# A change to a kernel

A Trainium2 kernel in raw Bass. Each change is traced through the code before it is run; then its result is given, and at the end why.

## The inputs

From the reference program:

~~~python
D_MODEL = 1024
BATCH = 1
SEQ = 256
DEPTH = 2
D_MIX = D_MODEL
MLSTM_HEADS = 4
MLSTM_DQK = D_MODEL // 8
MLSTM_DV = D_MODEL // 8
MLSTM_WIDTH = MLSTM_HEADS * MLSTM_DV
CONV_WIDTH = D_MIX - MLSTM_WIDTH
CONV_K = 3
CHUNK = 64
N_GROUPS = 4
EXPERTS_PER_GROUP = 4
TOP_K = 2
D_EXPERT = D_MODEL // 2
ALPHA = (2 * DEPTH) ** 0.25
BETA = (8 * DEPTH) ** -0.25
LN_EPS = 1e-5
IN_SIZES = (MLSTM_HEADS * MLSTM_DQK, MLSTM_HEADS * MLSTM_DQK, MLSTM_WIDTH, MLSTM_WIDTH,
            MLSTM_HEADS, MLSTM_HEADS, CONV_WIDTH, CONV_WIDTH, CONV_WIDTH)
D_IN = sum(IN_SIZES)
kernel_name = 'hybrid_mlstm_shortconv_hiermoe_deepnorm_adaln'
_drawn_inputs = setup_inputs
def setup_inputs(seed: int = 0) -> dict:
    key = jax.random.key(seed)
    ks = jax.random.split(key, 24)
    nrm = jax.random.normal
    H = MLSTM_HEADS
    G, E, F = N_GROUPS, EXPERTS_PER_GROUP, D_EXPERT
    x = nrm(ks[0], (BATCH, SEQ, D_MODEL), jnp.float32)
    c = nrm(ks[1], (BATCH, D_MODEL), jnp.float32)
    w_ada = nrm(ks[2], (DEPTH, D_MODEL, 6 * D_MODEL)) * (0.2 * D_MODEL ** -0.5)
    b_ada = 0.02 * nrm(ks[3], (DEPTH, 6 * D_MODEL))
    w_in = nrm(ks[4], (DEPTH, D_MODEL, D_IN)) * D_MODEL ** -0.5
    b_i = 0.1 * nrm(ks[5], (DEPTH, H))
    b_f = jnp.linspace(3.0, 6.0, H)[None, :] + 0.1 * nrm(ks[6], (DEPTH, H))
    b_gates = jnp.concatenate([b_i, b_f], axis=-1)
    mh_norm_w = 1.0 + 0.02 * nrm(ks[7], (DEPTH, MLSTM_WIDTH))
    w_conv = nrm(ks[8], (DEPTH, CONV_K, CONV_WIDTH)) * CONV_K ** -0.5
    w_out = nrm(ks[9], (DEPTH, D_MIX, D_MODEL)) * (BETA * D_MIX ** -0.5)
    ln1_g = 1.0 + 0.02 * nrm(ks[10], (DEPTH, D_MODEL))
    ln1_b = 0.02 * nrm(ks[11], (DEPTH, D_MODEL))
    w_grp = nrm(ks[12], (DEPTH, D_MODEL, G)) * D_MODEL ** -0.5
    b_grp = 0.01 * nrm(ks[13], (DEPTH, G))
    w_router = nrm(ks[14], (DEPTH, D_MODEL, G * E)) * D_MODEL ** -0.5
    b_router = 0.01 * nrm(ks[15], (DEPTH, G * E))
    w_gate = nrm(ks[16], (DEPTH, G, E, D_MODEL, F)) * D_MODEL ** -0.5
    w_up = nrm(ks[17], (DEPTH, G, E, D_MODEL, F)) * D_MODEL ** -0.5
    w_down = nrm(ks[18], (DEPTH, G, E, F, D_MODEL)) * (BETA * F ** -0.5)
    ln2_g = 1.0 + 0.02 * nrm(ks[19], (DEPTH, D_MODEL))
    ln2_b = 0.02 * nrm(ks[20], (DEPTH, D_MODEL))
    return {'x': x, 'c': c, 'w_ada': w_ada, 'b_ada': b_ada, 'w_in': w_in, 'b_gates': b_gates,
            'mh_norm_w': mh_norm_w, 'w_conv': w_conv, 'w_out': w_out, 'ln1_g': ln1_g,
            'ln1_b': ln1_b, 'w_grp': w_grp, 'b_grp': b_grp, 'w_router': w_router,
            'b_router': b_router, 'w_gate': w_gate, 'w_up': w_up, 'w_down': w_down,
            'ln2_g': ln2_g, 'ln2_b': ln2_b}
def setup_inputs(seed=0):
    import zlib
    import numpy as np
    out = dict(_drawn_inputs(seed))
    spreads = {}
    factors = {'mh_norm_w': 8.0, 'b_grp': 23.018, 'b_router': 20.486}
    for name, (base, spread) in spreads.items():
        noise = np.random.default_rng([zlib.crc32(name.encode()), seed]).standard_normal(out[name].shape)
        drawn = base * np.exp(spread * noise) if base else spread * noise
        out[name] = jnp.asarray(drawn.astype(out[name].dtype))
    for name, factor in factors.items():
        out[name] = (out[name] * factor).astype(out[name].dtype)
    return out
~~~

## The kernel

This version passes the check below. Parts that the changes do not touch are left out, as marked.

~~~python
from contextlib import ExitStack
import concourse.bass as bass
from concourse import mybir
ACT = mybir.ActivationFunctionType
ALU = mybir.AluOpType
AX = mybir.AxisListType
F32 = mybir.dt.float32
BF16 = mybir.dt.bfloat16
I32 = mybir.dt.int32
P = 128
HEADS = 4
EPS = 1e-5
CAP = 64
MASKED = -1e30
def trunk_kernel(nc, x, c, w_ada, b_ada, w_in, b_gates, mh_norm_w, w_conv, w_out, ln1_g, ln1_b,
                 w_grp, b_grp, w_router, b_router, w_gate, w_up, w_down, ln2_g, ln2_b, out):
    _, SEQ, D = x.shape
    DEPTH = w_in.shape[0]
    G, E, _, F = w_gate.shape[1:]
    T = SEQ // P
    KC = D // P
    FC = F // P
    DK = D // 8
    WM = HEADS * DK
    CH = WM // P
    EXPERTS = G * E
    PAIRS = EXPERTS // 2
# ... lines 28 to 32 left out
    RING = 6
    COLS = 512
    ADA1, PROJ, ADA2, WOUT, ADA3, MOE = 0, 4, 11, 15, 17, 21
# ... lines 36 to 43 left out
    with ctx:
# ... lines 45 to 48 left out
        bank = [ctx.enter_context(nc.psum_tensor(f"bank{i}", [P, COLS], F32)) for i in range(8)]
        ring = [sb(f"ring{i}", [P, KC, COLS]) for i in range(RING)]
        w_gates_sb = sb("w_gates_sb", [P, DEPTH, KC, 8])
        w_route_sb = sb("w_route_sb", [P, DEPTH, KC, G + EXPERTS])
        ident = sb("ident", [P, P])
        causal = sb("causal", [P, 3 * P])
        before = sb("before", [P, P])
# ... lines 56 to 65 left out
        b_route_col = sb("b_route_col", [G + EXPERTS, DEPTH])
# ... lines 67 to 73 left out
        mod = sb("mod", [P, 4, KC])
        part = sb("part", [P, 2, COLS])
        X = sb("X", [P, T, D])
        uT = sb("uT", [P, KC, SEQ])
        qT = sb("qT", [P, HEADS, SEQ])
# ... lines 79 to 87 left out
        hb = sb("hb", [P, T, WM])
# ... lines 89 to 107 left out
        tmp = sb("tmp", [P, COLS])
        logT = sb("logT", [G + EXPERTS, SEQ])
        logit = sb("logit", [P, T, G + EXPERTS])
        gmax = sb("gmax", [P, T, 1])
        grp1 = sb("grp1", [P, T, G])
        ew = sb("ew", [P, T, G, E])
# ... lines 114 to 121 left out
        dif = sb("dif", [P, T, G + 1])
        dexp = sb("dexp", [P, T, G + 1])
        wsum = sb("wsum", [P, T, 3])
        both = sb("both", [P, T, E])
        wboth = sb("wboth", [P, T, E])
        comb = sb("comb", [P, T, EXPERTS])
        mask = sb("mask", [P, T, EXPERTS])
        pos = sb("pos", [P, T, EXPERTS])
        pmax = sb("pmax", [P, 1])
        pall = sb("pall", [1, 1])
# ... lines 132 to 142 stand in the diff
        cols_landed = sem("cols_landed")
        small_landed = [sem(f"small_landed{l}") for l in range(DEPTH)]
        route_landed = sem("route_landed")
# ... lines 146 to 166 left out
        class ExpertSems:
            def __init__(self, tag):
# ... lines 169 to 171 left out
                self.xg_act = sem(f"xg_act{tag}")
                self.xg_dve = sem(f"xg_dve{tag}")
                self.gate = sem(f"gate_done{tag}")
                self.up = sem(f"up_done{tag}")
# ... lines 176 to 180 left out
                self.cTc = sem(f"combineT_copied{tag}")
                self.down = sem(f"down_done{tag}")
                self.dn_act = sem(f"down_act{tag}")
                self.dn_dve = sem(f"down_dve{tag}")
                self.added = sem(f"pair_added{tag}")
        main = ExpertSems("")
        over = [ExpertSems(f"_over{l}") for l in range(DEPTH)]
        over_landed = [[sem(f"over_landed{l}_{j}") for j in range(6)] for l in range(DEPTH)]
# ... lines 189 to 199 left out
        def slot(l, u):
            return (l * UNITS + u) % RING
        def arrived(eng, l, u, more=0):
            eng.wait_ge(landed[slot(l, u)], 16 * ((l * UNITS + u) // RING + 1) + 16 * more)
        def blocks_before(u):
            return [4, 8, 10, 12, 16, 20, 24][u]
        def released(eng, l, u):
            if u in ADA_UNIT:
                eng.wait_ge(ada_sum, 12 * l + ADA_UNIT.index(u) + 1)
            elif u < ADA2:
                eng.wait_ge(proj_done, NBLK * l + blocks_before(u - PROJ))
            elif u < MOE:
                eng.wait_ge(mix_done, 4 * l + 2 * (u - WOUT) + 2)
            else:
                pair, j = divmod(u - MOE, 6)
                expert_released(eng, PAIRS * l + pair, j)
        def expert_released(eng, n, j):
            if j < 4:
                eng.wait_ge((main.gate, main.up)[j // 2], 2 * n + j % 2 + 1)
            else:
                eng.wait_ge(main.down, 3 * n + 2 * (j % 2) + 1)
        def expert_dma(eng, l, p, j, s, signal):
            first = l * EXPERTS + 2 * p
            both = slice(first, first + 2) if isinstance(first, int) else bass.ds(first, 2)
            src = (wg_all, wu_all, wd_all)[j // 2][:, both, j % 2, :]
            dst = ring[s][:, :, :].rearrange("p (e r) n -> p e (r n)", e=2)
            eng.dma_start(dst, src).then_inc(signal, 16)
        def rows_of(c):
            return slice(c // 4 * COLS + c % 4, (c // 4 + 1) * COLS, 4)
        def load_gates(eng, l):
            eng.dma_start(b_gates_col[:, l:l + 1], b_gates[l].rearrange("(k a) -> k a", a=1)).then_inc(small_landed[l], 16)
            eng.dma_start(w_gates_sb[:, l, :, :], w_in[l].rearrange("(k p) n -> p k n", p=P)[:, :, COL_GATES:COL_GATES + 8]).then_inc(small_landed[l], 16)
        block = ctx.enter_context(nc.Block())
        @block.sync
        def _(sp):
            sp.dma_start(c_rows, c.rearrange("a (k p) -> (a k) p", p=P)).then_inc(c_landed, 16)
            for l in range(DEPTH):
                sp.dma_start(b_ada_rows[:, l, :], b_ada[l].rearrange("(k p) -> k p", p=P)).then_inc(cols_landed, 16)
                sp.dma_start(w_conv_rows[:, l, :], w_conv[l].rearrange("k (c p) -> (k c) p", p=P)).then_inc(cols_landed, 16)
                sp.dma_start(b_moe_rows[:, l, :], b_ada[l, 3 * D:5 * D].rearrange("(r n) -> r n", n=COLS)).then_inc(cols_landed, 16)
            for l in range(DEPTH):
                for u in range(MOE):
                    if l == 0 and u == PROJ:
                        for t in range(T):
                            sp.dma_start(X[:, t, :], x[0, t * P:(t + 1) * P, :]).then_inc(x_landed, 16)
                    if l * UNITS + u >= RING:
# ... lines 246 to 257 stand in the diff
                with sp.If(more != 0):
                    sp.wait_ge(main.down, 3 * PAIRS * (l + 1))
                    with sp.Fori(0, ROUNDS - 1) as r:
                        with sp.Fori(0, PAIRS) as p:
                            for j in range(6):
                                sp.wait_ge(over[l].down, 3 * (r * PAIRS + p))
                                expert_dma(sp, l, p, j, slot(l, MOE + j), over_landed[l][j])
                    sp.wait_ge(over[l].down, 3 * (ROUNDS - 1) * PAIRS)
            for t in range(T):
                sp.wait_ge(x_ready, 2 * T * (DEPTH - 1) + T + t + 1)
                sp.dma_start(out[0, t * P:(t + 1) * P, :], X[:, t, :]).then_inc(stored, 16)
            sp.wait_ge(stored, 16 * T)
        @block.gpsimd
        def _(pool):
# ... lines 272 to 274 left out
            def load_rows(l, which):
                g, b = ((ln1_g, ln1_b), (ln2_g, ln2_b))[which]
                gt = (2, 5)[which]
                pool.dma_start(gate_row[:, which, :], b_ada[l, gt * D:(gt + 1) * D].partition_broadcast(P)).then_inc(rows_landed, 16)
                pool.dma_start(ln_g[:, which, :], g[l].partition_broadcast(P)).then_inc(rows_landed, 16)
# ... lines 280 to 285 stand in the diff
            pool.memset(before[:, :], 1.0).then_inc(const_step, 1)
            pool.memset(ones[:, :], 1.0).then_inc(const_step, 1)
            pool.memset(pick_i[:, :], 0.0).then_inc(const_step, 1)
# ... lines 289 to 304 left out
            pool.iota(slots[:, :], pattern=[[1, CAP]], base=0, channel_multiplier=0,
                      allow_small_or_imprecise_dtypes=True).then_inc(const_step, 1)
            pool.iota(prefer[:, :], pattern=[[-1, G]], base=G, channel_multiplier=0,
# ... lines 308 to 310 left out
            for l in range(DEPTH):
                if l:
                    pool.wait_ge(x_ready, 2 * T * l)
# ... lines 314 to 319 stand in the diff
                n = 12 * l + i
                if i >= 2:
                    pe.wait_ge(ada_part, n - 1)
                arrived(pe, l, ADA_UNIT[i])
                w = ring[slot(l, ADA_UNIT[i])]
                for kc in range(KC):
# ... lines 326 to 329 left out
            def ada_extract(l, i):
# ... lines 331 to 333 left out
                else:
                    for q in range(4):
                        cols = slice(q, COLS, 4) if i >= 4 else slice(q * P, (q + 1) * P)
# ... lines 337 to 339 left out
            def ada_units(l, first, n):
                for i in range(first, first + n):
                    ada_unit(l, i)
                    if i > first:
                        ada_extract(l, i - 1)
                ada_extract(l, first + n - 1)
            def transpose_x(ready, value, step, cols):
                for t in range(T):
                    pe.wait_ge(ready, value + t * step)
                    for kc in range(KC):
# ... lines 350 to 359 left out
            def proj_channels(l, u, b0):
                arrived(pe, l, PROJ + u)
                w = ring[slot(l, PROJ + u)]
                for q in range(4):
                    wait_block(l, b0 + q)
                    for kc in range(KC):
                        last = pe.matmul(bank[4 + (b0 + q) % 4][:, 0:SEQ], w[:, kc, q * P:(q + 1) * P],
                                         uT[:, kc, :], start=(kc == 0), stop=(kc == KC - 1))
                    last.then_inc(proj_done, 1)
            def proj_tokens(l, u, b0):
                arrived(pe, l, PROJ + u)
                w = ring[slot(l, PROJ + u)]
                for t in range(T):
                    wait_block(l, b0 + t)
                    for kc in range(KC):
                        last = pe.matmul(bank[4 + (b0 + t) % 4][:, :], uT[:, kc, t * P:(t + 1) * P],
                                         w[:, kc, :], start=(kc == 0), stop=(kc == KC - 1))
# ... lines 377 to 382 stand in the diff
                                         X[:, t, rows_of(kc)], disp[b][:, t, :],
# ... lines 384 to 395 stand in the diff
            def hidden_T(S, n):
                pe.wait_ge(S.hh, n + 1)
                for f in range(FC):
                    last = pe.transpose(bank[6][:, f * P:(f + 1) * P], hh[:, f // 2 * SEQ + f % 2:(f // 2 + 1) * SEQ:2],
                                        ident[:, :])
                last.then_inc(S.hT, 1)
            def combine_T(S, n, b):
                pe.wait_ge(S.dispw, n + 1)
                for t in range(T):
                    last = pe.transpose(bank[7][:, t * P:(t + 1) * P], dispw[b][:, t, :], ident[:, :])
                last.then_inc(S.cT, 1)
            def down(S, n, s, here):
                def part_of(h, half):
                    for i in range(2):
                        f = 2 * h + i
                        for j in range(2):
                            last = pe.matmul(bank[6 + half][CAP * j:CAP * (j + 1), :], hhT[:, f, CAP * j:CAP * (j + 1)],
                                             ring[s[h]][:, 4 * j + 2 * i + half, :],
                                             start=(f == 0), stop=(f == FC - 1), tile_position=(0, CAP * j))
                    return last
                pe.wait_ge(S.hTc, n + 1)
                here(0)
                part_of(0, 0)
                pe.wait_ge(S.cTc, n + 1)
                part_of(0, 1).then_inc(S.down, 1)
# ... lines 421 to 455 stand in the diff
            pe.wait_ge(cols_landed, 16 * 3 * DEPTH)
            for i in range(DEPTH):
                pe.transpose(bank[7][:, 64 * i:64 * i + NMOD], b_ada_rows[:, i, :], ident[0:NMOD, 0:NMOD])
# ... lines 459 to 464 left out
            for l in range(DEPTH):
# ... lines 466 to 473 left out
                for kc in range(KC):
                    last = pe.matmul(bank[3][0:8, 0:SEQ], w_gates_sb[:, l, kc, :], uT[:, kc, :],
                                     start=(kc == 0), stop=(kc == KC - 1))
# ... lines 477 to 522 left out
                for half in range(2):
                    arrived(pe, l, WOUT + half)
                    w = ring[slot(l, WOUT + half)]
                    for t in range(T):
                        for kc in range(KC):
                            last = pe.matmul(bank[2 * t + half][:, :], mixT[:, kc, t * P:(t + 1) * P], w[:, kc, :],
                                             start=(kc == 0), stop=(kc == KC - 1))
# ... lines 530 to 534 left out
                pe.wait_ge(route_landed, 16 * 6 * DEPTH)
                for kc in range(KC):
                    last = pe.matmul(bank[6][0:G + EXPERTS, 0:SEQ], w_route_sb[:, l, kc, :], uT[:, kc, :],
                                     start=(kc == 0), stop=(kc == KC - 1))
                last.then_inc(logT_done, 1)
                for b in range(4):
                    pe.matmul(bank[b][:, :], zeros[:, 0:P], zeros[:, :], start=True, stop=False, skip_group_check=True)
                pe.wait_ge(logT_copied, l + 1)
                for t in range(T):
                    last = pe.transpose(bank[6][:, 32 * t:32 * t + G + EXPERTS], logT[:, t * P:(t + 1) * P],
                                        ident[0:G + EXPERTS, 0:G + EXPERTS])
# ... lines 546 to 549 left out
                pe.matmul(bank[6][:, 0:EXPERTS], before[:, :], mask[:, 0, :], start=True, stop=True)
                pe.matmul(bank[6][:, EXPERTS:2 * EXPERTS], ones[:, :], mask[:, 0, :], start=True, stop=False)
                pe.matmul(bank[6][:, EXPERTS:2 * EXPERTS], before[:, :], mask[:, 1, :],
                          start=False, stop=True).then_inc(pos_done, 1)
                ada_extract(l, GATE2)
                ada_extract(l, GATE2 + 1)
                gather(main, PAIRS * l, 0)
# ... lines 557 to 568 stand in the diff
                    s = [slot(l, MOE + j) for j in range(6)]
                    with pe.Fori(0, ROUNDS - 1) as r:
                        with pe.Fori(0, PAIRS) as p:
                            n = r * PAIRS + p
                            gather(S, n, 0)
# ... lines 574 to 585 stand in the diff
        def _(act):
            steps = [0]
            def link(ins):
                steps[0] += 1
                ins.then_inc(act_step, 1)
                act.wait_ge(act_step, steps[0])
            def ada_copies(l, first, n):
                for i in range(first, first + n):
# ... lines 594 to 597 left out
            def modulate(l, which):
                for kc in (2, 3, 6, 7):
                    act.wait_ge(xT_ready, 8 * l + 4 * which + kc // 2 + 1)
                    act.activation(uT[:, kc, :], bank[kc // 2][:, (kc % 2) * SEQ:(kc % 2 + 1) * SEQ], ACT.Identity,
                                   bias=mod[:, 2 * which, kc:kc + 1], scale=mod[:, 2 * which + 1, kc:kc + 1]).then_inc(uT_act, 1)
            def rsqrt(first, n, ready, value, done):
                act.wait_ge(ready, value)
                link(act.activation(lnv[:, first:first + n], var[:, first:first + n], ACT.Ln))
# ... lines 606 to 615 stand in the diff
                act.wait_ge(S.gate, 2 * n + 2)
                act.wait_ge(S.hh, n)
                act.activation(sg, bank[4][:, :], ACT.Silu).then_inc(S.sg, 1)
            def copies(S, n):
                act.wait_ge(S.hT, n + 1)
                act.activation(hb[:, 0, :], bank[6][:, :], ACT.Copy).then_inc(S.hTc, 1)
                act.wait_ge(S.down, 3 * n + 2)
                act.activation(dn[:, 0:COLS], bank[6][:, :], ACT.Copy).then_inc(S.dn_act, 1)
            load_gates(act, 0)
            act.wait_ge(cT_ready, 1)
            for kc in range(KC):
                last = act.activation(cond[:, kc, :], bank[6][:, 256 + kc:257 + kc].to_broadcast([P, 32]), ACT.Silu)
            last.then_inc(cond_ready, 1)
# ... lines 629 to 645 stand in the diff
                link(act.activation(gate_ln, gate_neg, ACT.Exp))
                act.activation(gate_ln, gate_ln, ACT.Ln, bias=1.0).then_inc(ln_ready, 1)
                for b in range(8):
                    act.wait_ge(proj_done, NBLK * l + b + 1)
                    act.activation((qT, kT)[b // 4][:, b % 4, :], bank[4 + b % 4][:, 0:SEQ], ACT.Copy).then_inc(proj_act, 1)
# ... lines 651 to 677 left out
                ada_copies(l, 9, 1)
                act.wait_ge(mod_ready, 2 * l + 2)
                modulate(l, 1)
# ... lines 681 to 703 stand in the diff
                    if l + 1 < DEPTH:
                        ada_copies(l + 1, t, 1)
                    ln_rsqrt(l, 1, t)
        @block.vector
        def _(dve):
# ... lines 709 to 713 left out
            def modulate(l, which):
                for kc in (0, 1, 4, 5):
                    dve.wait_ge(xT_ready, 8 * l + 4 * which + kc // 2 + 1)
                    dve.tensor_scalar(uT[:, kc, :], bank[kc // 2][:, (kc % 2) * SEQ:(kc % 2 + 1) * SEQ],
                                      mod[:, 2 * which + 1, kc:kc + 1], mod[:, 2 * which, kc:kc + 1],
                                      ALU.mult, ALU.add).then_inc(uT_dve, 1)
            def newton(first, n, ready, value):
                dve.wait_ge(ready, value)
                link(dve.tensor_tensor(nt[:, first:first + n], rstd[:, first:first + n], rstd[:, first:first + n], ALU.mult))
                link(dve.tensor_tensor(nt[:, first:first + n], nt[:, first:first + n], var[:, first:first + n], ALU.mult))
                link(dve.tensor_scalar(nt[:, first:first + n], nt[:, first:first + n], -0.5, 1.5, ALU.mult, ALU.add))
                link(dve.tensor_tensor(rstd[:, first:first + n], rstd[:, first:first + n], nt[:, first:first + n], ALU.mult))
            def gate_rows(l, which, i0):
                for half in range(2):
                    dve.wait_ge(ada_ext, 12 * l + i0 + half + 1)
                    cols = slice(half * COLS, (half + 1) * COLS)
                    dve.scalar_tensor_tensor(out=gate_row[:, which, cols], in0=bank[4 + half][:, :], scalar=1.0,
                                             in1=gate_row[:, which, cols], op0=ALU.add, op1=ALU.add).then_inc(gate_row_ready, 1)
            def shift_scale(l):
                dve.wait_ge(ada_ext, 12 * l + 10)
                dve.tensor_tensor(mod[:, 2, :], bank[6][:, 2 * KC:3 * KC], b_ada_col[:, l, 3 * KC:4 * KC], ALU.add)
                dve.scalar_tensor_tensor(out=mod[:, 3, :], in0=bank[6][:, 4 * KC:5 * KC], scalar=1.0,
                                         in1=b_ada_col[:, l, 4 * KC:5 * KC], op0=ALU.add, op1=ALU.add).then_inc(mod_ready, 1)
            def residual_norm(l, which, between=None):
                def add(t, half):
                    if which == 0:
                        dve.wait_ge(mix_done, 4 * l + 2 * half + t + 1)
                    elif half == 0 and t == 0:
                        dve.wait_ge(y_done, l + 1)
                    cols = slice(half * COLS, (half + 1) * COLS)
                    link(dve.tensor_tensor(tmp[:, :], bank[2 * t + half][:, :], gate_row[:, which, cols], ALU.mult))
                    link(dve.scalar_tensor_tensor(out=X[:, t, cols], in0=X[:, t, cols], scalar=ALPHA,
                                                  in1=tmp[:, :], op0=ALU.mult, op1=ALU.add))
                    link(dve.bn_stats(stats[:, t, half, :], X[:, t, cols]))
                def moments(t):
                    link(dve.bn_aggr(mv[:, t, :], stats[:, t, :, :].rearrange("p a b -> p (a b)")))
                    dve.tensor_scalar(var[:, t:t + 1], mv[:, t, 1:2], EPS, None, ALU.add).then_inc(var_ready, 1)
                def centre(t):
                    link(dve.scalar_tensor_tensor(out=X[:, t, :], in0=X[:, t, :], scalar=mv[:, t, 0:1],
                                                  in1=ln_g[:, which, :], op0=ALU.subtract, op1=ALU.mult))
                def finish(t):
                    newton(t, 1, rs_ready, T * (2 * l + which) + t + 1)
                    dve.scalar_tensor_tensor(out=X[:, t, :], in0=X[:, t, :], scalar=rstd[:, t:t + 1],
                                             in1=ln_b[:, which, :], op0=ALU.mult, op1=ALU.add).then_inc(x_ready, 1)
                add(0, 0)
                if which == 0:
# ... lines 760 to 774 stand in the diff
                    between()
                    dve.wait_ge(mod_ready, 2 * l + 2)
            def first_of(value, biggest, chosen):
# ... lines 778 to 781 left out
            def halves(e0):
                for j in range(2):
                    e = e0 + j
                    yield slice(CAP * j, CAP * (j + 1)), slice(e, e + 1) if isinstance(e, int) else bass.ds(e, 1)
            def build_disp(S, e0, b):
                for half, e in halves(e0):
                    for t in range(T):
                        last = dve.tensor_scalar(disp[b][:, t, half], slots[:, :], pos[:, t, e], None, ALU.is_equal)
                last.then_inc(S.disp, 1)
            def build_dispw(S, e0, b):
                for half, e in halves(e0):
                    for t in range(T):
                        last = dve.tensor_scalar(dispw[b][:, t, half], slots[:, :], pos[:, t, e], comb[:, t, e],
                                                 ALU.is_equal, ALU.mult)
                last.then_inc(S.dispw, 1)
# ... lines 797 to 806 stand in the diff
                dve.wait_ge(S.sg, n + 1)
# ... lines 808 to 816 stand in the diff
            dve.memset(zeros[:, :], 0.0)
            dve.memset(v_ext[:, :, :, DK:DK + 1], 1.0)
            dve.memset(zT[:, :, 0:2], 0.0)
# ... lines 820 to 825 left out
            for l in range(DEPTH):
                if l == 0:
                    dve.wait_ge(cols_ready, 1)
                    for i in range(DEPTH):
                        dve.tensor_copy(b_ada_col[:, i, 0:3 * KC], bank[7][:, 64 * i:64 * i + 3 * KC])
                        dve.tensor_copy(b_ada_col[:, i, 3 * KC:5 * KC].rearrange("p (r k) -> p r k", k=4),
# ... lines 832 to 836 left out
                dve.tensor_tensor(mod[:, 0, :], bank[6][:, 0:KC], b_ada_col[:, l, 0:KC], ALU.add)
                last = dve.scalar_tensor_tensor(out=mod[:, 1, :], in0=bank[6][:, KC:2 * KC], scalar=1.0,
                                                in1=b_ada_col[:, l, KC:2 * KC], op0=ALU.add, op1=ALU.add)
# ... lines 840 to 844 left out
                link(dve.tensor_scalar(gate_pre, bank[3][0:8, 0:SEQ], b_gates_col[:, l:l + 1], None, ALU.add))
# ... lines 846 to 868 left out
                for h in range(HEADS):
# ... lines 870 to 872 left out
                    dve.scalar_tensor_tensor(out=expo[:, h, SEQ:SEQ + P], in0=g[:, P:SEQ], scalar=a_col[:, 1, h:h + 1],
                                             in1=causal[:, SEQ:SEQ + P], op0=ALU.add, op1=ALU.add).then_inc(arg_ready, 1)
# ... lines 875 to 903 left out
                dve.tensor_scalar(var[:, :], mv_h[:, :, 1], EPS, None, ALU.add).then_inc(hvar_ready, 1)
# ... lines 905 to 917 left out
                dve.tensor_tensor(hb[:, :, :], hb[:, :, :], o_sig[:, :, :], ALU.mult).then_inc(h_ready, 1)
# ... lines 919 to 933 left out
                dve.wait_ge(route_landed, 16 * 6 * DEPTH)
                dve.tensor_scalar(logT[:, :], bank[6][0:G + EXPERTS, 0:SEQ], b_route_col[:, l:l + 1], None,
                                  ALU.add).then_inc(logT_copied, 1)
# ... lines 937 to 944 left out
                link(dve.tensor_reduce(sel[:, :, :], ew[:, :, :, :].rearrange("p t g e -> p t e g"), AX.X, ALU.add))
                link(dve.tensor_reduce(m1[:, :, :], sel[:, :, :], AX.X, ALU.max))
                first_of(sel[:, :, :], m1[:, :, :], top1[:, :, :])
                link(dve.scalar_tensor_tensor(out=sel2[:, :, :], in0=top1[:, :, :], scalar=MASKED, in1=sel[:, :, :],
                                              op0=ALU.mult, op1=ALU.add))
                link(dve.tensor_reduce(m2[:, :, :], sel2[:, :, :], AX.X, ALU.max))
                dve.tensor_tensor(dif[:, :, G:G + 1], m2[:, :, :], m1[:, :, :], ALU.subtract).then_inc(dif_ready, 1)
                first_of(sel2[:, :, :], m2[:, :, :], top2[:, :, :])
                link(dve.tensor_tensor(both[:, :, :], top1[:, :, :], top2[:, :, :], ALU.add))
                dve.tensor_tensor(mask[:, :, :].rearrange("p t (g e) -> p t g e", g=G),
                                  both[:, :, :].unsqueeze(2).to_broadcast([P, T, G, E]),
                                  grp1[:, :, :].unsqueeze(3).to_broadcast([P, T, G, E]), ALU.mult).then_inc(mask_ready, 1)
                dve.wait_ge(pos_done, l + 1)
                link(dve.scalar_tensor_tensor(out=pos[:, :, :], in0=bank[6][:, 0:2 * EXPERTS].rearrange("p (t e) -> p t e", t=T),
                                              scalar=1.0, in1=mask[:, :, :], op0=ALU.add, op1=ALU.mult))
                link(dve.tensor_scalar(pos[:, :, :], pos[:, :, :], -1.0, None, ALU.add))
                dve.tensor_reduce(pmax[:, :], pos[:, :, :].rearrange("p t e -> p (t e)"), AX.X, ALU.max).then_inc(pmax_ready, 1)
                build_disp(main, 0, 0)
                gate_rows(l, 1, GATE2)
                dve.wait_ge(dexp_ready, l + 1)
                dve.tensor_reduce(wsum[:, :, 0:1], dexp[:, :, 0:G], AX.X, ALU.add)
                link(dve.tensor_scalar(wsum[:, :, 1:2], dexp[:, :, G:G + 1], 1.0, None, ALU.add))
                link(dve.tensor_tensor(wsum[:, :, 0:1], wsum[:, :, 0:1], wsum[:, :, 1:2], ALU.mult))
                link(dve.reciprocal(wsum[:, :, 0:1], wsum[:, :, 0:1]))
                link(dve.tensor_tensor(wboth[:, :, :], top2[:, :, :], dexp[:, :, G:G + 1].to_broadcast([P, T, E]), ALU.mult))
                link(dve.tensor_tensor(wboth[:, :, :], wboth[:, :, :], top1[:, :, :], ALU.add))
                link(dve.tensor_tensor(wboth[:, :, :], wboth[:, :, :], wsum[:, :, 0:1].to_broadcast([P, T, E]), ALU.mult))
                link(dve.tensor_tensor(comb[:, :, :].rearrange("p t (g e) -> p t g e", g=G),
# ... lines 973 to 999 stand in the diff
                    with dve.Fori(0, ROUNDS - 1) as r:
                        dve.wait_ge(S.disp, r * PAIRS)
                        dve.tensor_scalar(pos[:, :, :], pos[:, :, :], -float(CAP), None, ALU.add).then_inc(S.added, 1)
                        dve.wait_ge(S.added, (r + 1) * (PAIRS + 1) - PAIRS)
                        dve.memset(scm[:, :, :], 0.0)
                        with dve.Fori(0, PAIRS) as p:
# ... lines 1006 to 1014 stand in the diff
_INS = ['x', 'c', 'w_ada', 'b_ada', 'w_in', 'b_gates', 'mh_norm_w', 'w_conv', 'w_out', 'ln1_g', 'ln1_b',
        'w_grp', 'b_grp', 'w_router', 'b_router', 'w_gate', 'w_up', 'w_down', 'ln2_g', 'ln2_b']
def kernel(**inputs):
# ... lines 1018 to 1031 left out
~~~

## The check

Each version is built for the chip and then run in the instruction-level simulator with its race detector on. The run must end, and the outputs must be finite and agree with the reference within bounds. A version can fail by a data race, a semaphore race, a deadlock, NaN or inf, wrong values, a read of memory that it has not written, or a refusal by the build. The simulator fills memory that was never written with NaN and refuses most reads of bytes that still belong to an earlier tile. The race detector takes semaphore waits and drains, with what follows from them, as order. Queue order serves between TensorE's matmuls and transposes, except in the row-tile case below; on another engine it does not order a compute instruction's write after an earlier compute instruction's read, whatever the distance. It also counts as data races, when nothing orders them, two engines on one PSUM bank and 32-partition quadrant, reads included; two matmuls from different row tiles of one tiling mode into one bank and quadrant; and two Pool instructions in which different Q7 cores both read or both write the same 16 partitions, the cores being counted from each operand's start partition. A wait on an engine's compute instruction covers its earlier compute instructions. Most reads of SBUF or PSUM bytes last written under another tensor's name are refused, padding included.

## Change 1, to the kernel above

~~~diff
--- before.py
+++ after.py
@@ -132,11 +132,12 @@
         flag = sb("flag", [1, DEPTH], I32)
         disp = [ccT[:, i, :].rearrange("p (t s) -> p t s", t=T) for i in range(2)]
         dispw = [ccT[:, 2 + i, :].rearrange("p (t s) -> p t s", t=T) for i in range(2)]
-        xg = qT[:, :, :].rearrange("p h s -> p (h s)").rearrange("p (k s) -> p k s", k=KC)
+        xg = [buf.rearrange("p h s -> p (h s)").rearrange("p (k s) -> p k s", k=KC)
+              for buf in (qT[:, :, :], uT[:, 0:4, :])]
         dn = kT[:, :, :].rearrange("p h s -> p (h s)")
         sg, hh = o_sig[:, 0, :], o_sig[:, 1, :]
         hhT = hb[:, 0, :].rearrange("p (f s) -> p f s", f=FC)
-        combT = hb[:, 1, 0:SEQ]
+        combT = [hb[:, 1, i * SEQ:(i + 1) * SEQ] for i in range(2)]
         landed = [sem(f"landed{i}") for i in range(RING)]
         x_landed = sem("x_landed")
         c_landed = sem("c_landed")
@@ -246,12 +247,9 @@
                         prev = (l, u - RING) if u >= RING else (l - 1, UNITS + u - RING)
                         released(sp, *prev)
                     sp.dma_start(ring[slot(l, u)][:, :, :], unit_source(l, u)).then_inc(landed[slot(l, u)], 16)
-                for j in range(6):
-                    released(sp, l, MOE + j - RING)
-                    expert_dma(sp, l, 0, j, slot(l, MOE + j), landed[slot(l, MOE + j)])
-                with sp.Fori(1, PAIRS) as p:
+                for p in range(PAIRS):
                     for j in range(6):
-                        expert_released(sp, PAIRS * l + p - 1, j)
+                        released(sp, l, MOE + 6 * p + j - RING)
                         expert_dma(sp, l, p, j, slot(l, MOE + j), landed[slot(l, MOE + j)])
                 sp.wait_ge(flag_ready, l + 1)
                 more = sp.value_load(flag[0:1, l:l + 1])
@@ -280,6 +278,14 @@
                 pool.dma_start(ln_b[:, which, :], b[l].partition_broadcast(P)).then_inc(rows_landed, 16)
                 if which == 0:
                     pool.dma_start(mh_w[:, :], mh_norm_w[l].partition_broadcast(P)).then_inc(rows_landed, 16)
+            def load_route(i):
+                pool.dma_start(b_route_col[0:G, i:i + 1], b_grp[i].rearrange("(k a) -> k a", a=1)).then_inc(route_landed, 16)
+                pool.dma_start(b_route_col[G:G + EXPERTS, i:i + 1], b_router[i].rearrange("(k a) -> k a", a=1)).then_inc(route_landed, 16)
+                for h in range(2):
+                    pool.dma_start(w_route_sb[:, i, 4 * h:4 * h + 4, 0:G],
+                                   w_grp[i].rearrange("(h p j) n -> p h j n", p=P, j=4)[:, h, :, :]).then_inc(route_landed, 16)
+                    pool.dma_start(w_route_sb[:, i, 4 * h:4 * h + 4, G:G + EXPERTS],
+                                   w_router[i].rearrange("(h p j) n -> p h j n", p=P, j=4)[:, h, :, :]).then_inc(route_landed, 16)
             pool.memset(ident[:, :], 0.0).then_inc(const_step, 1)
             pool.memset(partials[:, :], 0.0).then_inc(const_step, 1)
             pool.memset(causal[:, :], 0.0).then_inc(const_step, 1)
@@ -314,6 +320,11 @@
                 arrived(pool, l, PROJ + 1)
                 load_rows(l, 0)
                 load_rows(l, 1)
+                if l == 0:
+                    for i in range(DEPTH):
+                        load_route(i)
+                    for i in range(1, DEPTH):
+                        load_gates(pool, i)
         @block.tensor
         def _(pe):
             def ada_unit(l, i):
@@ -377,6 +388,9 @@
                     last.then_inc(proj_done, 1)
             def gather(S, n, b):
                 pe.wait_ge(S.disp, n + 1)
+                if S is main and n % PAIRS:
+                    pe.wait_ge(S.dn_act, n - 1)
+                    pe.wait_ge(S.dn_dve, n - 1)
                 for kc in range(KC):
                     for t in range(T):
                         last = pe.matmul(bank[6 + kc // 4][:, (kc % 4) * P:(kc % 4 + 1) * P],
@@ -384,12 +398,12 @@
                                          start=(t == 0), stop=(t == T - 1))
                     if kc % 4 == 3:
                         last.then_inc(S.gath, 1)
-            def gate_up(bk, s, here, done):
+            def gate_up(bk, b, s, here, done):
                 for h in range(2):
                     here(h)
                     for k in range(4):
                         for j in range(2):
-                            last = pe.matmul(bank[bk][CAP * j:CAP * (j + 1), :], xg[:, 4 * h + k, CAP * j:CAP * (j + 1)],
+                            last = pe.matmul(bank[bk][CAP * j:CAP * (j + 1), :], xg[b][:, 4 * h + k, CAP * j:CAP * (j + 1)],
                                              ring[s[h]][:, 4 * j + k, :], start=(h == 0 and k == 0),
                                              stop=(h == 1 and k == 3), tile_position=(0, CAP * j))
                     last.then_inc(done, 1)
@@ -421,35 +435,37 @@
                 here(1)
                 part_of(1, 0).then_inc(S.down, 1)
                 part_of(1, 1).then_inc(S.down, 1)
-            def combine(S, n):
-                pe.wait_ge(S.cTc, n + 1)
-                for half in range(2):
-                    pe.wait_ge((S.dn_act, S.dn_dve)[half], n + 1)
-                    for t in range(T):
-                        last = pe.matmul(bank[2 * t + half][:, :], combT[:, t * P:(t + 1) * P],
-                                         dn[:, half * COLS:(half + 1) * COLS], start=False, stop=False,
-                                         skip_group_check=True)
-                last.then_inc(S.added, 1)
-            def pair(l, p, b, first=False, final=False):
-                n = PAIRS * l + p
-                turn = p
+            def combine(S, n, b, half):
+                if half == 0:
+                    pe.wait_ge(S.cTc, n + 1)
+                pe.wait_ge((S.dn_act, S.dn_dve)[half], n + 1)
+                for t in range(T):
+                    last = pe.matmul(bank[2 * t + half][:, :], combT[b][:, t * P:(t + 1) * P],
+                                     dn[:, half * COLS:(half + 1) * COLS], start=False, stop=False,
+                                     skip_group_check=True)
+                if half:
+                    last.then_inc(S.added, 1)
+            def pair(l, p):
+                n, b = PAIRS * l + p, p % 2
                 s = [slot(l, MOE + j) for j in range(6)]
                 pe.wait_ge(main.xg_act, n + 1)
                 pe.wait_ge(main.xg_dve, n + 1)
-                gate_up(4, s[0:2], lambda i: arrived(pe, l, MOE + i, turn), main.gate)
-                if first:
+                gate_up(4, b, s[0:2], lambda i: arrived(pe, l, MOE + i, p), main.gate)
+                if p + 1 < PAIRS:
+                    gather(main, n + 1, 1 - b)
+                if p == 0:
                     pe.wait_ge(flag_ready, l + 1)
-                else:
-                    combine(main, n - 1)
-                gate_up(5, s[2:4], lambda i: arrived(pe, l, MOE + 2 + i, turn), main.up)
-                if not final:
-                    gather(main, n + 1, 1 - b)
+                gate_up(5, b, s[2:4], lambda i: arrived(pe, l, MOE + 2 + i, p), main.up)
+                if p:
+                    combine(main, n - 1, 1 - b, 0)
+                if p + 1 < PAIRS:
                     pe.wait_ge(main.xg_act, n + 2)
-                hidden_T(main, n)
-                if not final:
                     pe.wait_ge(main.xg_dve, n + 2)
                 combine_T(main, n, b)
-                down(main, n, s[4:6], lambda i: arrived(pe, l, MOE + 4 + i, turn))
+                hidden_T(main, n)
+                if p:
+                    combine(main, n - 1, 1 - b, 1)
+                down(main, n, s[4:6], lambda i: arrived(pe, l, MOE + 4 + i, p))
             pe.wait_ge(consts, 1)
             pe.wait_ge(c_landed, 16)
             pe.transpose(bank[6][:, 256:256 + KC], c_rows, ident[0:KC, 0:KC]).then_inc(cT_ready, 1)
@@ -557,12 +573,10 @@
                 pe.wait_ge(gate_row_ready, 4 * l + 4)
                 pe.wait_ge(pmax_ready, l + 1)
                 pe.transpose(bank[5][0:1, 0:P], pmax[:, :], ident[:, :]).then_inc(pmaxT_done, 1)
-                pair(l, 0, 0, first=True)
-                with pe.Fori(0, (PAIRS - 2) // 2) as i:
-                    pair(l, 2 * i + 1, 1)
-                    pair(l, 2 * i + 2, 0)
-                pair(l, PAIRS - 1, 1, final=True)
-                combine(main, PAIRS * (l + 1) - 1)
+                for p in range(PAIRS):
+                    pair(l, p)
+                for half in range(2):
+                    combine(main, PAIRS * (l + 1) - 1, (PAIRS - 1) % 2, half)
                 more = pe.value_load(flag[0:1, l:l + 1])
                 with pe.If(more != 0):
                     S = over[l]
@@ -574,12 +588,13 @@
                             pe.wait_ge(S.xg_act, n + 1)
                             pe.wait_ge(S.xg_dve, n + 1)
                             here = lambda j: pe.wait_ge(over_landed[l][j], 16 * n + 16)
-                            gate_up(4, s[0:2], lambda i: here(i), S.gate)
-                            gate_up(5, s[2:4], lambda i: here(2 + i), S.up)
+                            gate_up(4, 0, s[0:2], lambda i: here(i), S.gate)
+                            gate_up(5, 0, s[2:4], lambda i: here(2 + i), S.up)
                             hidden_T(S, n)
                             combine_T(S, n, 0)
                             down(S, n, s[4:6], lambda i: here(4 + i))
-                            combine(S, n)
+                            combine(S, n, 0, 0)
+                            combine(S, n, 0, 1)
                 pe.matmul(bank[0][:, :], zeros[:, 0:P], zeros[:, :], start=False, stop=True,
                           skip_group_check=True).then_inc(y_done, 1)
         @block.scalar
@@ -606,10 +621,10 @@
                 act.activation(rstd[:, first:first + n], lnv[:, first:first + n], ACT.Exp, scale=-0.5).then_inc(done, 1)
             def ln_rsqrt(l, which, t):
                 rsqrt(t, 1, var_ready, T * (2 * l + which) + t + 1, rs_ready)
-            def xg_half(S, n):
+            def xg_half(S, n, b):
                 act.wait_ge(S.gath, 2 * n + 1)
                 for kc in range(4):
-                    last = act.activation(xg[:, kc, :], bank[6][:, kc * P:(kc + 1) * P], ACT.Identity,
+                    last = act.activation(xg[b][:, kc, :], bank[6][:, kc * P:(kc + 1) * P], ACT.Identity,
                                           bias=mod[:, 2, kc:kc + 1], scale=mod[:, 3, kc:kc + 1])
                 last.then_inc(S.xg_act, 1)
             def silu(S, n):
@@ -629,17 +644,6 @@
             for l in range(DEPTH):
                 done = T if l else 0
                 ada_copies(l, done, 4 - done)
-                if l == 0:
-                    for i in range(1, DEPTH):
-                        load_gates(act, i)
-                    for i in range(DEPTH):
-                        act.dma_start(b_route_col[0:G, i:i + 1], b_grp[i].rearrange("(k a) -> k a", a=1)).then_inc(route_landed, 16)
-                        act.dma_start(b_route_col[G:G + EXPERTS, i:i + 1], b_router[i].rearrange("(k a) -> k a", a=1)).then_inc(route_landed, 16)
-                        for h in range(2):
-                            act.dma_start(w_route_sb[:, i, 4 * h:4 * h + 4, 0:G],
-                                          w_grp[i].rearrange("(h p j) n -> p h j n", p=P, j=4)[:, h, :, :]).then_inc(route_landed, 16)
-                            act.dma_start(w_route_sb[:, i, 4 * h:4 * h + 4, G:G + EXPERTS],
-                                          w_router[i].rearrange("(h p j) n -> p h j n", p=P, j=4)[:, h, :, :]).then_inc(route_landed, 16)
                 act.wait_ge(mod_ready, 2 * l + 1)
                 modulate(l, 0)
                 act.wait_ge(neg_ready, l + 1)
@@ -681,23 +685,19 @@
                 act.wait_ge(dif_ready, l + 1)
                 act.activation(dexp[:, :, :], dif[:, :, :], ACT.Exp).then_inc(dexp_ready, 1)
                 ada_copies(l, GATE2, 2)
-                xg_half(main, PAIRS * l)
-                def pair(p, final=False):
+                xg_half(main, PAIRS * l, 0)
+                for p in range(PAIRS):
                     n = PAIRS * l + p
                     silu(main, n)
-                    if not final:
-                        xg_half(main, n + 1)
+                    if p + 1 < PAIRS:
+                        xg_half(main, n + 1, (p + 1) % 2)
                     copies(main, n)
-                pair(0)
-                with act.Fori(0, PAIRS - 2) as p:
-                    pair(p + 1)
-                pair(PAIRS - 1, final=True)
                 act.wait_ge(flag_ready, l + 1)
                 more = act.value_load(flag[0:1, l:l + 1])
                 with act.If(more != 0):
                     with act.Fori(0, ROUNDS - 1) as r:
                         with act.Fori(0, PAIRS) as p:
-                            xg_half(over[l], r * PAIRS + p)
+                            xg_half(over[l], r * PAIRS + p, 0)
                             silu(over[l], r * PAIRS + p)
                             copies(over[l], r * PAIRS + p)
                 for t in range(T):
@@ -760,15 +760,15 @@
                     add(1, 0)
                 add(0, 1)
                 moments(0)
+                centre(0)
                 if which == 0:
-                    centre(0)
+                    finish(0)
+                    add(1, 1)
                 else:
                     add(1, 0)
-                add(1, 1)
+                    finish(0)
+                    add(1, 1)
                 moments(1)
-                if which == 1:
-                    centre(0)
-                finish(0)
                 centre(1)
                 finish(1)
                 if between:
@@ -797,10 +797,10 @@
             def build(S, e0, b):
                 build_disp(S, e0, b)
                 build_dispw(S, e0, b)
-            def xg_half(S, n):
+            def xg_half(S, n, b):
                 dve.wait_ge(S.gath, 2 * n + 2)
                 for kc in range(4, KC):
-                    last = dve.tensor_scalar(xg[:, kc, :], bank[7][:, (kc - 4) * P:(kc - 3) * P], mod[:, 3, kc:kc + 1],
+                    last = dve.tensor_scalar(xg[b][:, kc, :], bank[7][:, (kc - 4) * P:(kc - 3) * P], mod[:, 3, kc:kc + 1],
                                              mod[:, 2, kc:kc + 1], ALU.mult, ALU.add)
                 last.then_inc(S.xg_dve, 1)
             def hidden(S, n):
@@ -808,9 +808,9 @@
                 dve.wait_ge(S.up, 2 * n + 2)
                 dve.wait_ge(S.hT, n)
                 dve.tensor_tensor(hh, sg, bank[5][:, :], ALU.mult).then_inc(S.hh, 1)
-            def combine_copy(S, n):
+            def combine_copy(S, n, b):
                 dve.wait_ge(S.cT, n + 1)
-                dve.tensor_copy(combT, bank[7][:, 0:SEQ]).then_inc(S.cTc, 1)
+                dve.tensor_copy(combT[b], bank[7][:, 0:SEQ]).then_inc(S.cTc, 1)
             def down_copy(S, n):
                 dve.wait_ge(S.down, 3 * n + 3)
                 dve.tensor_copy(dn[:, COLS:2 * COLS], bank[7][:, :]).then_inc(S.dn_dve, 1)
@@ -973,27 +973,20 @@
                                        wboth[:, :, :].unsqueeze(2).to_broadcast([P, T, G, E]),
                                        grp1[:, :, :].unsqueeze(3).to_broadcast([P, T, G, E]), ALU.mult))
                 build_dispw(main, 0, 0)
-                xg_half(main, PAIRS * l)
+                xg_half(main, PAIRS * l, 0)
                 dve.wait_ge(pmaxT_done, l + 1)
                 link(dve.tensor_reduce(pall[:, :], bank[5][0:1, 0:P], AX.X, ALU.max))
                 dve.tensor_scalar(flag[:, l:l + 1], pall[:, :], float(CAP), None, ALU.is_ge).then_inc(flag_ready, 1)
                 build(main, 2, 1)
-                def pair(p, b, more=True, final=False):
-                    n = PAIRS * l + p
+                for p in range(PAIRS):
+                    n, b = PAIRS * l + p, p % 2
+                    if p + 1 < PAIRS:
+                        xg_half(main, n + 1, 1 - b)
                     hidden(main, n)
-                    if not final:
-                        xg_half(main, n + 1)
-                    combine_copy(main, n)
-                    if more:
+                    combine_copy(main, n, b)
+                    if p + 2 < PAIRS:
                         build(main, 2 * p + 4, b)
                     down_copy(main, n)
-                pair(0, 0)
-                with dve.Fori(0, (PAIRS - 4) // 2) as i:
-                    pair(2 * i + 1, 1)
-                    pair(2 * i + 2, 0)
-                pair(PAIRS - 3, 1)
-                pair(PAIRS - 2, 0, more=False)
-                pair(PAIRS - 1, 1, more=False, final=True)
                 more = dve.value_load(flag[0:1, l:l + 1])
                 with dve.If(more != 0):
                     S = over[l]
@@ -1006,9 +999,9 @@
                             n = r * PAIRS + p
                             dve.wait_ge(S.cT, n)
                             build(S, 2 * p, 0)
-                            xg_half(S, n)
+                            xg_half(S, n, 0)
                             hidden(S, n)
-                            combine_copy(S, n)
+                            combine_copy(S, n, 0)
                             down_copy(S, n)
                         dve.wait_ge(S.added, (r + 1) * (PAIRS + 1))
                 residual_norm(l, 1)
~~~

### Trace

1. The hunks in order.
- Views: `xg` becomes two buffers (qT, and uT chunks 0 to 3). `combT` becomes two 256-column pieces of `hb[:,1,:]`.
- sync: the loop over pairs is unrolled, with `released(...)` in place of `expert_released`.
- pool: `load_route` is added, and the route and later gate loads move here from the ACT queue.
- PE: `gather` gains waits on dn_act and dn_dve. `gate_up` takes b. `combine` is split by half. `pair` is reordered: gather right after the gate matmuls, combine half 0 after the up matmuls, then combine_T, hidden_T, combine half 1, down.
- PE main and over loops: unrolled, or given b=0.
- ACT: `xg_half` takes b, the loads are removed, the pair loop is unrolled.
- DVE: `residual_norm` is reordered. `xg_half` and `combine_copy` take b. `xg_half(n+1)` now precedes `hidden(n)`. The pair loop is unrolled.

2. Shapes. EXPERTS is 16, so PAIRS is 8. KC is 8, and uT[:,0:4,:] holds 4*256 = 1024 columns, which is 8*128, so the xg view fits. WM is 512, so the combT pieces are columns 0 to 255 and 256 to 511 of `hb[:,1]`. hhT stays in `hb[:,0]`. All views keep their tensor's name.

3. Does writing xg[1] over uT disturb a reader? The first write is pair 1, where ACT waits `S.gath` at 2*1+1 = 3 and DVE waits 4. PE raises these after the logT matmuls, the last printed readers of uT. Those matmuls in turn need all of modulate's values. The xg halves land in chunks that the other engine had modulated, but the same path through PE orders them. For the next layer, modulate waits xT_ready, which PE raises after every gate and up matmul. This is ordered.

4. xg reuse: xg_half(n+1) writes the buffer that gate_up(n-1) read. Both of those gate_ups precede gather(n+1) on PE, and the writers wait for that gather. combT[b] at pair n was last read by combine(n-2), whose half 1 runs inside pair n-1. `dve.wait_ge(S.cT, n + 1)` covers it. disp[b] and dispw[b] are rebuilt after cT n+1, hence after gather(n) and combine_T(n).

5. Sync: for p=0, u is 15 to 20 and goes to the mix_done and ada_sum branches as before. For p>=1, u = MOE + 6(p-1) + j, and divmod gives pair p-1, j. These are the old values. `arrived(..., p)` adds 16p on each slot, matching one DMA per pair per slot.

6. Pool loads: 2+4 = 6 DMAs per layer on route_landed, 12 in total, against `16 * 6 * DEPTH` = 192, which is 12*16. The two gate loads for layer 1 give small_landed[1] 32, as before. All are waited at the full count. The destinations have no earlier writer in the printed lines. Lines 272 to 274 are left out, but they precede the new helper.

7. Is there a cycle in the pair loop? Pair 0: PE does gate, gather(1) (disp 2 is built before the loop), up, waits xg 2, combine_T, then hidden_T. ACT does silu(0), xg_half(1), copies(0). DVE does xg_half(1), hidden(0), combine_copy(0), build, down_copy(0). Each wait is met by something earlier. Pair 3: gather(4) waits disp 5 (built in DVE trip 2) and dn_act, dn_dve at 3 (down copies of pair 2). DVE trip 2 finishes on down 9, raised by PE's pair 2. No cycle. Pair 7 has no gather and its waits are all reachable.

8. Banks 4 and 5. gate_up(4) for n follows hidden_T(n-1), which waited `S.hh` at n, and DVE's hidden followed ACT's silu read. Bank 5's reader, hidden(n-1), is covered by the same wait. At p=0 `flag_ready` covers the pmax read, and gate_row_ready covers gate_rows.

9. Bank 6. For p=0 to 6, gather(n+1) waits dn_act at n, so the down copy of n-1 has left. hidden_T comes after xg_act n+2. At p=7, combine half 0 has waited dn_act at n, so ACT's read of bank 6 is over before hidden_T.

10. Bank 7, middle trip p=3, n=3: gather(4) waits `S.dn_dve` at 3, so down_copy(2) is finished. Then xg_dve 5 is awaited before combine_T(3) writes columns 0 to 255. This is ordered.

11. Bank 7, last trip p=7, n=7, layer 0. What waits does PE pass before combine_T(7)?
- xg_act 8 and xg_dve 8: DVE raises the eighth xg_dve in trip 6, at its start, before hidden(6) and down_copy(6).
- arrived waits for the slots: their DMAs wait on main.gate, main.up and main.down, all PE increments.
- `if p + 1 < PAIRS` skips the gather with its dn_dve wait, and skips the xg wait.
- `combine(main, n - 1, 1 - b, 0)`: cTc at 7, raised by combine_copy(6), which DVE issues before down_copy(6), and dn_act at 7.
- dispw at 8: built in trip 5.

12. Could dn_act 7 carry DVE's read transitively? ACT's copies(6) waits hT 7 and down 3*6+2 = 20. Its earlier waits in that trip are gate 14, hh 6 and gath 15. down_copy(6) itself waits down 21 and raises dn_dve to 7. Nothing ACT saw follows it. The old order had combine(6) wait both dn_act 7 and dn_dve 7 before any bank 7 write in pair 7. Now the first wait on dn_dve 7 is `combine(main, n - 1, 1 - b, 1)`, two calls after combine_T. hidden_T's hh 8 would also cover it, since hidden(7) follows down_copy(6), but hidden_T too comes after combine_T.

13. So DVE's `tensor_copy(dn[:, COLS:2 * COLS], bank[7][:, :])` of pair 6 and PE's transposes into `bank[7][:, t * P:...]` of pair 7 share bytes, bank and quadrants with no order between them. The Trainium skill's PSUM page says two engines on one bank and quadrant must be semaphore-guarded. The gate and up matmuls lie between in time, so values would probably survive, but the detector goes by waits. It recurs in layer 1.

14. dn reuse: ACT writes half 0 after down 3n+2, and PE's down follows both combine halves of n-1. Half 1 waits down 3n+3. Both are ordered.

15. residual_norm: finish(0) now precedes add(1,1). rs_ready for t=0 needs only var_ready from moments(0). For which=1, ACT first runs ada_copies(l+1, 0, 1), whose waits and banks are left out. The printed lines show no dependence on add(1,1). X rows 0 and 1 are disjoint, and add links its tmp uses.

16. Over path: b=0 throughout. combine halves 0 and 1 run in sequence, and `added` is raised once, in half 1. Counts are unchanged.

17. Weighing: the one fault found is the missing dn_dve order before combine_T in the last pair of each layer, independent of schedule. The forecast is a data race on PSUM bank 7 between DVE's down copy of pair 6 and PE's combine transpose of pair 7, in layer 0.

Verdict before the run: it fails with a data race (chance of passing: 4 in 100).

### Result

The version failed with a data race.

~~~text
PsumBankConflict: PSUM bank conflict (core 0): PE WRITE(bank7) and the earlier DVE READ(bank7) both use PSUM bank 7, partitions 0-31, and nothing orders them: the earlier instruction is DVE instruction #316 and engine PE is only synchronized with DVE instructions through #315.
Prior Instruction I-4455 : DVE TensorCopy wait:S[down_done]>=21 out=[dt.float32@kT_set+512:[[1024, 128], [1, 512]]] in=[dt.float32@bank7_set:[[512, 128], [1, 512]]]  update:S[down_dve]++1
Current Instruction I-1793 :  PE Matmult wait:S[dispw_built]>=8 out=[dt.float32@bank7_set:[[512, 128], [1, 128]]] in=[dt.float32@ident_set:[[128, 128], [1, 128]], dt.float32@ccT_set+768:[[1024, 128], [1, 128]]] start_tensor_calc=True stop_tensor_calc=True is_transpose=True tile_size=(128, 128) tile_position=(0, 0) 
~~~

## Trying a fix

Steps 11 to 13 found it: DVE TensorCopy I-4455, waiting `down_done` 21, is pair 6's `down_copy`; PE Matmult I-1793, waiting `dispw_built` 8, is pair 7's `combine_T`. PE's synchronization stops at DVE #315, just before #316. Pair 7 needs `main.dn_dve` at n there.

~~~diff
--- before.py
+++ after.py
@@ -462,4 +462,6 @@
                     pe.wait_ge(main.xg_act, n + 2)
                     pe.wait_ge(main.xg_dve, n + 2)
+                else:
+                    pe.wait_ge(main.dn_dve, n)
                 combine_T(main, n, b)
                 hidden_T(main, n)
~~~

The new wait is for 7 in layer 0 and 15 in layer 1. `down_copy` of the preceding pair raises it and needs only that pair's PE work, so no cycle arises. No count or space changes. The remaining risk is `finish(0)` raising `x_ready` before `add(1, 1)` reads bank 3, while the next transposes may write it; the left-out lines decide that. The same order in layer 0 drew no message, which makes a pass likely. Chance of passing: 82 in 100.

The patched version passed the check.

The patched version passed, which confirms that the missing `dn_dve` order was the only fault the check found here; it was not run on a chip. The patch cures the fault and gives up only the overlap of `combine_T` with the preceding `down_copy`, which was the hazard itself. Both layers take the new wait. The bank 3 risk that the try named rested on left-out lines and drew no message. The failing run stopped before `residual_norm(0, 1)`, so its silence spoke only for `which == 0` in layer 0; the patched version's pass covers the other calls too.

## Why change 1 failed

The deciding rule is that two engines on one PSUM bank and quadrant need a semaphore order between them, reads included; it stands in the check, in the message and on the Trainium skill's PSUM page. Before the change, the whole `combine(main, n - 1)` ran before `gate_up(5, ...)` and waited both `dn_act` and `dn_dve`, in the last pair too.

On a chip the hazard is real: overlap raises `PSUM_COLLISION`, and an early write would spoil the copied data. Pair 7's gate and up matmuls lie between and wait on nothing after `down` 21, so an overlap looks unlikely; not run.

The trace in hindsight. The forecast was right. Steps 11 to 13 decided it, and they hold: they list the waits that PE passes in trip 7 and name the bank 7 pair that the message then shows. The result settles the doubt of step 12, whether ACT's `dn_act` 7 carries DVE's read: it does not. The patched version's pass supports the closed checks on deadlock, `route_landed` (12*16 = 192) and xg reuse. The recurrence in layer 1 is not run for the failing version. Step 15 rested partly on ACT's left-out `ada_copies` lines, and it did not ask whether the transposes that `finish(0)` lets through could write bank 3 before `add(1, 1)` reads it; the printed lines alone do not settle that. The trace named no second fault, and the patched version showed none.

To carry over. When a combine is split and its second half moves later, check in the last trip, where guarded gathers and their waits drop out, that every write to the shared PSUM bank and quadrant is still ordered after the other engine's last read of it, by a wait on that read or by waits that imply it.
